# A change to a kernel

A Trainium2 kernel in Tile. Each change is traced through the code before it is run; then its result is given, and at the end why.

## The inputs

From the reference program:

~~~python
D_MODEL = 1024
BATCH = 1
SEQ = 512
DEPTH = 1
N_MEM = 256
D_MIX = D_MODEL
HEAD_DIM = 64
RET_WIDTH = D_MIX // 2
RWKV_WIDTH = D_MIX - RET_WIDTH
RET_HEADS = RET_WIDTH // HEAD_DIM
RWKV_HEADS = RWKV_WIDTH // HEAD_DIM
RET_CHUNK = 128
ROPE_BASE = 10000.0
DECAY_LORA = 64
AAA_LORA = 64
GATE_LORA = 160
RET_PROJ = 4 * RET_WIDTH
RWKV_PROJ = 3 * RWKV_WIDTH + DECAY_LORA + AAA_LORA + GATE_LORA
D_IN_PROJ = RET_PROJ + RWKV_PROJ
XATTN_HEADS = 4
XATTN_HEAD_DIM = D_MODEL // XATTN_HEADS
D_FF = 4 * D_MODEL
RMS_EPS = 1e-6
GN_EPS_RET = 1e-5
GN_EPS_RWKV = 64e-5
N_MIXERS = 4
N_HEADS_TOTAL = D_MODEL // HEAD_DIM
HPM = N_HEADS_TOTAL // N_MIXERS
GW = HPM * HEAD_DIM
MIX_WIDTH = GW * N_MIXERS
DIFF_QK_DIM = HEAD_DIM // 2
D_FF_2 = 2816
CONV_WIDTH = 3
NUM_BUCKETS = 32
MAX_EXACT = NUM_BUCKETS // 2
MAX_DISTANCE = 128
N_BIAS_HEADS = 2 * HPM
Q_BLOCK = 128
CMP_LEN = 32
CMP_STRIDE = 16
SEL_LEN = 64
N_SEL = 16
WINDOW = 512
FORCED_SCORE = 1.0e4
NEG = -1.0e30
EPS = 1e-6
def setup_inputs(seed=0):
    out = dict(first_inputs(seed))
    for name, value in second_inputs(seed + 1).items():
        if name != "x":
            out[name + "_2"] = value
    return out
def setup_inputs(seed=0):
    import zlib
    import numpy as np
    out = dict(_drawn_inputs(seed))
    spreads = {}
    factors = {'ret_gn_w': 2.909,
     'ret_gn_b': 6.914,
     'rwkv_w_up': 8.0,
     'rwkv_a0': 3.73,
     'rwkv_a_up': 3.728,
     'rwkv_k_k': 3.344,
     'rwkv_k_a': 2.977,
     'rwkv_gn_w': 3.242,
     'rwkv_gn_b': 8.0,
     'norm_xattn': 8.0,
     'norm_mem': 7.541,
     'norm_mix_g_2': 8.0,
     'norm_ffn_g_2': 8.0,
     'diff_qnorm_g_2': 8.0,
     'diff_knorm_g_2': 8.0,
     'diff_lambda_2': 24.256,
     'diff_subln_g_2': 41.865,
     'fox_qnorm_g_2': 8.0,
     'fox_knorm_g_2': 8.0,
     'fox_b_f_2': 36.571,
     'nsa_qnorm_g_2': 8.0,
     'nsa_knorm_g_2': 8.0,
     'ffn_conv_b_2': 23.691,
     'nsa_pe_2': 3.518}
    for name, (base, spread) in spreads.items():
        noise = np.random.default_rng([zlib.crc32(name.encode()), seed]).standard_normal(out[name].shape)
        drawn = base * np.exp(spread * noise) if base else spread * noise
        out[name] = __import__('jax').numpy.asarray(drawn.astype(out[name].dtype))
    for name, factor in factors.items():
        out[name] = (out[name] * factor).astype(out[name].dtype)
    return out
~~~

## The kernel

This version passes the check below. Parts that the changes do not touch are left out, as marked.

~~~python
import itertools
import math
from contextlib import ExitStack
import numpy as np
import concourse.bass as bass
import concourse.tile as tile
from concourse import mybir
F32 = mybir.dt.float32
F32R = mybir.dt.float32r
I32 = mybir.dt.int32
AF = mybir.ActivationFunctionType
OP = mybir.AluOpType
AX = mybir.AxisListType
PSUM = bass.MemoryType.PSUM
DRAM = bass.MemoryType.DRAM
S = 512
D = 1024
NT = 4
KT = 8
MEM = 256
FF = 4096
FF2 = 2816
EPS = 1e-6
LNEXP, SILU, SIGM = "natural_log_exp_and_others", "silu_and_others", "sigmoid_and_others"
SETS = {AF.Ln: (LNEXP,), AF.Exp: (LNEXP,), AF.Silu: (SILU,), AF.Sin: (SILU,), AF.Sigmoid: (SIGM,), AF.Tanh: (SIGM, SILU)}
NE = 10
PEND = 1
FI = (0, 1, 3, 4, 9, 12, 15, 17, 19, 22, 23, 24, 25, 27, 30, 32)
LA = 2
RAW2 = 1
MID = 2
ADB = 2
# ... lines 33 to 40 stand in the diff
BP = (0, 1, 2, 3)
KAPPA = math.exp(-0.5)
OFFS = 32.0 * KAPPA
SH_PERM = np.concatenate([np.arange(64) + 64 * h for j in range(4) for h in (2 * j + 1, 2 * j)])
def _cols(v):
    v = np.asarray(v).reshape(-1)
    n = -(-v.size // 128)
    out = np.zeros(n * 128, v.dtype)
    out[:v.size] = v
    return out.reshape(n, 128).T
def _rows(a):
    a = np.asarray(a)
    out = np.zeros((128, a.shape[1]), a.dtype)
    out[:a.shape[0]] = a
    return out
def _bucket(dist):
    n = np.maximum(dist, 0)
    f = np.float32
    large = 16 + (np.log(np.maximum(n, 1).astype(f) / f(16)) / f(math.log(128 / 16)) * f(16)).astype(np.int32)
    return np.where(n < 16, n, np.minimum(large, 31))
def _tables(x):
    f = np.float32
    sh = SH_PERM
    half = np.arange(128) // 64
    s, t = np.arange(128)[:, None], np.arange(128)[None]
    tm = {"norm_mix": _cols(x["norm_mix"])}
    t0, tr, t1, t2, tb = {}, {}, {}, {}, {}
    t0["ident"] = np.eye(128, dtype=f)
    t0["ones"] = np.ones((128, 128), f)
    t0["omean"] = np.full((128, 128), 1.0 / D, f)
    t0["bones"] = (half[:, None] == half[None]).astype(f)
    t0["sel32"] = np.tile(np.eye(32, dtype=f), (4, 1))
    for n in ("norm_mem", "norm_xattn", "norm_mlp", "norm_final", "norm_mix_g_2", "norm_ffn_g_2", "ada_b_2", "c_2"):
# ... lines 74 to 81 stand in the diff
    i = np.arange(128, dtype=np.float64)
    gq, gc = np.zeros((128, 4, 128)), np.zeros((128, 4))
    for h in range(8):
        r = slice(64 * (h % 2), 64 * (h % 2) + 64)
        gq[r, h // 2] = np.exp(log_g[h] * (i + 1.0))
        gc[r, h // 2] = np.exp(128.0 * log_g[h])
    tr["gq"] = gq.reshape(128, 512).astype(f)
    tr["gk"] = (np.exp(-log_g[None] * (i[:, None] + 1.0)) / 8.0).astype(f)
    tr["gc"] = gc.astype(f)
    tr["inv"] = np.broadcast_to((10000.0 ** (-np.arange(32, dtype=f) / 32)).astype(f), (128, 32))
    t1["id2"] = np.concatenate([np.eye(64), np.eye(64)]).astype(f)
    for n in ("ret_gn_w", "ret_gn_b"):
        tr[n] = _cols(x[n])
    for n in ("rwkv_gn_w", "rwkv_gn_b"):
        t1[n] = _cols(x[n])
    mu = np.asarray(x["rwkv_mu"])[0]
    t1["mu_r"] = _cols(mu[:512][sh])
    t1["mu_k"] = _cols(mu[512:1024][sh])
    t1["mu_v"] = _cols(mu[1024:1536])
    t1["mu_l"] = _cols(mu[1536:1664])
    t1["mu_g"] = _cols(mu[1664:1824])
    for n in ("w0", "a0", "k_k", "k_a"):
        t1[n] = _cols(np.asarray(x["rwkv_" + n])[0][sh])
    t1["r_k"] = _cols(np.asarray(x["rwkv_r_k"]).reshape(-1)[sh])
    t1["waup"] = np.concatenate([np.asarray(x["rwkv_w_up"])[0][:, sh], np.asarray(x["rwkv_a_up"])[0][:, sh]])
    g = np.asarray(x["rwkv_g_up"])[0]
    t1["gup0"] = g[:128]
    t1["gup1"] = _rows(g[128:])
    quarter = np.arange(128) // 32
    t2["bmean32"] = ((quarter[:, None] == quarter[None]) / 32.0).astype(f)
    d = s - np.arange(512)[None] + 384
    t2["neg"] = np.where(d < 0, f(-1e30), f(0))
    t2["negs"] = np.where(d <= 0, f(-1e30), f(0))
    dist = np.arange(512)
    tb["onehot"] = _rows((np.arange(32)[:, None] == _bucket(dist)[None]).astype(f))
# ... lines 117 to 119 left out
    t2["nsel"] = _rows(nsel.reshape(4, 512))
    t2["cvalid"] = (np.arange(128)[:, None] >= 31).astype(f)
    rep = lambda v, n: np.tile(np.asarray(v).reshape(-1), n)[:, None]
    t2["dq"], t2["dk"] = rep(x["diff_qnorm_g_2"], 4), rep(x["diff_knorm_g_2"], 4)
    t2["sub"] = rep(x["diff_subln_g_2"], 2)
    t2["fq"], t2["fk"] = rep(x["fox_qnorm_g_2"], 2), rep(x["fox_knorm_g_2"], 2)
    t2["nq"] = rep(x["nsa_qnorm_g_2"], 2)
    nk = np.asarray(x["nsa_knorm_g_2"])[0]
    t2["nkc"] = rep(nk[0], 2)
    t2["nsw"] = np.concatenate([nk[1], nk[2]])[:, None]
    t2["bf"] = _cols(x["fox_b_f_2"])
    t2["lam"] = np.broadcast_to(np.asarray(x["diff_lambda_2"]).reshape(1, 128), (128, 128))
    tb["rel"] = _rows(np.asarray(x["rel_bias_2"]))
    t2["pe"] = np.asarray(x["nsa_pe_2"])[0].transpose(0, 2, 1).reshape(128, 32)
    cw = np.asarray(x["ffn_conv_w_2"])[0]
    for i in range(3):
        t2[f"cw{i}"] = _cols(cw[i])
    t2["cb"] = _cols(x["ffn_conv_b_2"])
    return t0, tr, t1, t2, tb, tm
# ... lines 139 to 143 left out
def _weights(x):
    out = []
    def add(w, cols, rows=None):
# ... lines 147 to 149 left out
    sl = lambda o, n=256: slice(o, o + n)
# ... lines 151 to 215 left out
class _Program:
# ... lines 217 to 243 left out
        return self.tc.tile_pool(name="ps", bufs=1, space=PSUM, reuse_waits="tile")
    def bank(self, tag):
        return self.ps.tile([128, 512], F32, tag=tag, bufs=self.pbufs[tag], name=tag)
    def mmps(self):
        return self.bank("mm")
    def axps(self):
        return self.bank("ax")
    def act(self, out, in_, func=AF.Copy, **k):
        want = SETS.get(func)
        if want is None:
            return self.nc.scalar.activation(out=out, in_=in_, func=func, **k)
        if self.aset not in want:
            self.aset = want[0]
            load = self.nc.scalar.preload_act_table_set(self.aset).ins
            for x in self.aseg:
                self.after(load, x)
            self.aload, self.aseg = load, []
        i = self.nc.scalar.activation(out=out, in_=in_, func=func, **k)
        self.after(i.ins, self.aload)
        self.aseg.append(i.ins)
        return i
# ... lines 265 to 267 left out
    def tt(self, out, a, b, op, eng=None):
        return (eng or self.nc.vector).tensor_tensor(out, a, b, op=op)
# ... lines 270 to 275 left out
    def mm(self, out, lhsT, rhs, start, stop, **k):
        return self.nc.tensor.matmul(out, lhsT, rhs, start=start, stop=stop, **k)
    def tr(self, out, in_):
        n = in_.shape[0]
        return self.nc.tensor.transpose(out, in_, self.c["ident"][:n, :n])
    def split(self, hi, lo, src):
        self.act(hi, src)
        self.tt(lo, src, hi.bitcast(F32), OP.subtract)
    def half(self, src, n, i):
        t = self.wp.tile([128, 1024], F32, tag="wraw", bufs=2, name="wraw")[:, :n]
        return t, src[:, i * n:(i + 1) * n]
    def halves(self, src):
        out = []
        for i in range(2):
            t, s = self.half(src, src.shape[1] // 2, i)
# ... lines 291 to 293 left out
    def fetch(self, nk, ncol, between=None):
        nc = self.nc
        n = nk * ncol
        src = self.a["weights"][self.woff:self.woff + 128 * n].rearrange("(p c) -> p c", p=128)
        self.woff += 128 * n
        hi, lo = [self.wp.tile([128, 2048], F32R, tag=t, name=t)[:, :n] for t in ("whi", "wlo")]
        for i in range(2):
            r, s = self.half(src, n // 2, i)
            for z in range(2 if between else 1):
                m = n // 4 if between else n // 2
                c = slice(z * m, (z + 1) * m)
                d = slice(i * n // 2 + z * m, i * n // 2 + (z + 1) * m)
# ... lines 306 to 319 left out
    def gemm_t(self, acts, evac, n=512, base=0, kmajor=False, ks=None, sh=None, tag="mm", mid=None):
# ... lines 321 to 324 left out
        cols = [slice(m * 128, m * 128 + 128) for m in range(ncol // 128)]
        if kmajor:
            bias = [()] * len(cols)
            if sh is not None:
# ... lines 329 to 336 left out
                for m, c in enumerate(cols):
                    self.tr(pc[:, 2 * m:2 * m + 2], row[:, c])
# ... lines 339 to 370 left out
    def gemm_n(self, acts, evac, nt=NT, kmajor=False, tag="mm"):
        nk, ncol, hi, lo = self.chunk()
        ah, al = acts
        tok = lambda t: slice(128 * t, 128 * t + 128)
        if kmajor:
            ps = [self.axps()[:, :ncol] for _ in range(nt)]
            for k in range(nk):
                for t, o in enumerate(ps):
                    self.mm3(o, ah(k)[:, tok(t)], al(k)[:, tok(t)], hi[:, k], lo[:, k], k == 0, k == nk - 1)
            def drain(fn=evac):
                for t, o in enumerate(ps):
                    fn(t, 1, o.unsqueeze(1))
            return drain() if evac else drain
        out = []
        for g in range(0, nt, 2):
            ps = self.bank(tag)
            for i in range(2):
                t = tok(g + i)
# ... lines 389 to 409 left out
    def first_norm(self, GA, p1, pr, xp):
# ... lines 411 to 432 left out
        for n, t in zip("cs", tabs):
            v = pr.tile([128, NT, 2, 32], F32, name="scaled" + n)
            self.tt(v.rearrange("p t z e -> p t (z e)"), t.rearrange("p t z e -> p t (z e)"),
                    rc.unsqueeze(2).broadcast_to([128, NT, 64]), OP.mult)
# ... lines 437 to 448 left out
    def rope_tables(self, pr, rp):
# ... lines 450 to 455 left out
        self.tt(ang, pf.unsqueeze(2).broadcast_to([128, NT, 32]),
                self.c["inv"].unsqueeze(1).broadcast_to([128, NT, 32]), OP.mult)
# ... lines 458 to 494 left out
    def ret_half(self, u, acts, rt, tabs, rc=None, finish=None, drain=None):
        nc, c = self.nc, self.c
        cosd, sins = tabs
        qN = rt.tile([128, NT, 256], F32, tag="qN", name="qN")
        kN = rt.tile([128, NT, 256], F32, tag="kN", name="kN")
        vN = rt.tile([128, NT, 256], F32, tag="vN", name="vN")
        sg = rt.tile([128, 2, S], F32, tag="sg", name="sg")
        def rope(dst, scale):
            def evac(t0, n, ps):
                t = slice(t0, t0 + n)
                p4 = ps.rearrange("p i (h e) -> p i h e", e=64)
                t1 = rt.tile([128, 2, 4, 64], F32, tag="rope1", bufs=2, name="rope1")[:, :n]
                t2 = rt.tile([128, 2, 4, 2, 32], F32, tag="rope2", bufs=2, name="rope2")[:, :n]
                cs = cosd[:, t].rearrange("p i z e -> p i (z e)").unsqueeze(2).broadcast_to([128, n, 4, 64])
                self.tt(t1, p4, cs, OP.mult)
                for z in range(2):
                    sn = sins[:, t, z].unsqueeze(2).broadcast_to([128, n, 4, 32])
                    src = ps.rearrange("p i (h z e) -> p i h z e", z=2, e=32)[:, :, :, 1 - z]
                    self.tt(t2[:, :, :, z], src, sn, OP.mult)
                o = dst[:, t].rearrange("p i (h e) -> p i h e", e=64)
                t2f = t2.rearrange("p i h z e -> p i h (z e)")
                if scale is None:
                    self.tt(o, t1, t2f, OP.add, nc.gpsimd)
                else:
                    self.tt(t1, t1, t2f, OP.add, nc.gpsimd)
                    self.tt(o, t1, scale.broadcast_to([128, n, 4, 64]), OP.mult, nc.gpsimd)
            return evac
        def ev_v(t0, n, ps):
            if rc is None:
                self.act(vN[:, t0:t0 + n], ps)
                return
            for i in range(n):
                self.act(vN[:, t0 + i], ps[:, i], AF.Copy, scale=rc[:, t0 + i:t0 + i + 1])
        gk = c["gk"][:, 4 * u:4 * u + 4].unsqueeze(1).unsqueeze(3)
        if drain:
            drain[0](rope(qN, None))
            drain[1](rope(kN, gk))
        else:
            self.gemm_n(acts, rope(qN, None))
            self.gemm_n(acts, rope(kN, gk))
# ... lines 535 to 546 left out
        for t in range(3):
            for j in range(2):
                for h in range(2):
                    f = slice(128 * j + 64 * h, 128 * j + 64 * h + 64)
                    self.mm(kv[64 * h:64 * h + 64, t, j], kN[:, t, f], vN[:, t, f], True, True)
        R = rt.tile([128, 3, 2, 64], F32, tag="R", name="R")
        gc = c["gc"][:, 2 * u:2 * u + 2].unsqueeze(2).broadcast_to([128, 2, 64])
# ... lines 554 to 557 left out
        for j in range(2):
            jj = 2 * u + j
            f = slice(128 * j, 128 * j + 128)
            qT = rt.tile([128, S], F32, tag="qT", bufs=2, name="qT")
            kT = rt.tile([128, S], F32, tag="kT", bufs=2, name="kT")
            pq = self.axps()
            for t in range(NT):
                self.tr(pq[:, 128 * t:128 * t + 128], qN[:, t, f])
            gq = c["gq"][:, 128 * jj:128 * jj + 128].unsqueeze(1).broadcast_to([128, 4, 128])
            self.tt(qT.rearrange("p (t i) -> p t i", t=4), pq.rearrange("p (t i) -> p t i", t=4), gq, OP.mult)
            pk = self.axps()
            for t in range(NT):
                self.tr(pk[:, 128 * t:128 * t + 128], kN[:, t, f])
            self.act(kT, pk)
            sT = rt.tile([128, 2, NT, 128], F32, tag="sT", bufs=1, name="sT")
            for h in range(2):
                r = slice(64 * h, 64 * h + 64)
                sp = self.axps().rearrange("p (t i) -> p t i", t=NT)
                for t in range(NT):
                    tok = slice(128 * t, 128 * t + 128)
                    self.mm(sp[:, t], kT[r, tok], qT[r, tok], True, True)
                cm = c["causal"].unsqueeze(1).broadcast_to([128, 4, 128])
                self.tt(sT[:, h], sp, cm, OP.mult)
            yp = self.axps()
            for t in range(NT):
                tok = slice(128 * t, 128 * t + 128)
                for h in range(2):
                    r = slice(64 * h, 64 * h + 64)
                    self.mm(yp[r, tok], vN[:, t, 128 * j + 64 * h:128 * j + 64 * h + 64], sT[:, h, t], True, t == 0)
                    if t:
                        self.mm(yp[r, tok], R[r, t - 1, j], qT[r, tok], False, True)
            y = rt.tile([128, S], F32, tag="y", bufs=2, name="y")
            self.act(y, yp)
            z = self.group_norm(rt, y, 1e-5, self.hgw[:, jj:jj + 1], self.p["ret_gn_b"][:, jj:jj + 1])
# ... lines 592 to 606 left out
    def t2(self, name):
        return self.rw.tile([128, S], F32, tag="t2", bufs=self.n2, name=name)
    def tv(self, name):
        return self.rw.tile([128, S], F32, tag="tv", bufs=4, name=name)
    def t4(self, name):
        return self.rw.tile([128, 2 * S], F32, tag="t4", bufs=self.n4, name=name)
# ... lines 613 to 617 left out
    def rwkv(self, acts, GA, p1, pers, rw):
        self.p1, self.rw, self.pers = p1, rw, pers
        self.n2, self.n4 = N2, N4
# ... lines 621 to 640 left out
        for op in ORDER.split():
            if op[0] == "m":
                for _ in range(int(op[1])):
# ... lines 644 to 650 left out
            elif op[0] == "b":
                self.rwkv_b(int(op[1]))
            else:
                gens = [self.rwkv_c(int(q), st[int(q)], gl, yw) for q in op[1:]]
                while gens:
                    gens = [g for g in gens if next(g, 0)]
        for k in range(4):
            self.split(y[0][:, 4 + k], y[1][:, 4 + k], yw[k])
        return y, o, [self.gemm_t(self.acts_of(y), None, base=4 * i, ks=[4, 5, 6, 7], kmajor=True, tag=t) for i, t in enumerate(HOLD)]
    def rwkv_lora(self, acts):
        nc, p, p1 = self.nc, self.p, self.p1
        wa = p1.tile([128, S], F32, tag="wa", name="wa")
        gl = [p1.tile([128, S], F32, tag=f"gl{i}", name=f"gl{i}") for i in range(2)]
        def ev(m, ps):
            if m == 0:
                self.shift(wa, ps, "mu_l", 0)
                self.act(wa[0:64], wa[0:64], AF.Tanh)
            else:
                self.shift(gl[m - 1], ps, "mu_g", m - 1)
                self.act(gl[m - 1], gl[m - 1], AF.Sigmoid)
        self.gemm_t(acts, ev)
        self.gemm_t(acts, ev, base=2)
        both = p1.tile([128, 4128], F32, tag="lo16", name="sgwa")
        sall = both[:, :2080].rearrange("p (j c i) -> p j c i", j=4, i=65)
        aall = both[:, 2080:].rearrange("p (j s) -> p j s", s=S)
        nc.gpsimd.memset(sall[:, :, :, 0:1], 0.0)
        for j in range(4):
            f = slice(128 * j, 128 * j + 128)
            pw = self.axps()
            self.mm(pw, p["waup"][0:64, f], wa[0:64], True, True)
            self.act(sall[:, j, :, 1:], pw.rearrange("p (c i) -> p c i", i=64), AF.Sigmoid, bias=p["w0"][:, j:j + 1])
            pa = self.axps()
# ... lines 683 to 696 stand in the diff
        col = slice(j, j + 1)
        r, k = self.t2("r"), self.t2("k")
        self.gemm_t(acts, lambda m, ps: self.shift(r if m == 0 else k, ps, "mu_r" if m == 0 else "mu_k", j))
        if j % 2 == 0:
            for m in range(2):
                vs[j + m] = self.tv("v")
            self.gemm_t(acts, lambda m, ps: self.shift(vs[j + m], ps, "mu_v", j + m))
        v = vs[j]
        yield
        flat = sgw.rearrange("p c i -> p (c i)")
        nc.vector.tensor_tensor_scan(flat, c["reset"], flat, 0.0, OP.mult, OP.add)
        Pt = self.rw.tile([128, 8, 65], F32, tag="Pt", name="Pt")
        self.act(Pt, sgw, AF.Exp, scale=-KAPPA, bias=self.const(OFFS))
        Q = sgw[:, :, 1:]
        ch = lambda t: t.rearrange("p (c i) -> p c i", i=64)
        self.act(Q, Q, AF.Exp, scale=KAPPA, bias=self.const(-OFFS))
        pc = p1.tile([128, 8], F32, name=f"pc{j}")
        self.ts(pc, Pt[:, :, 64], math.exp(-OFFS))
        sq = self.t2("sq")
        self.act(sq, k, AF.Square, scale=p["k_k"][:, col])
        ss = self.axps()
        self.mm(ss, c["bones"], sq, True, True)
        rn = sq
        self.ts(rn, ss, 1e-24, None, OP.max)
        self.act(rn, rn, AF.Ln, scale=2.0 ** 30)
        self.act(rn, rn, AF.Exp, scale=-0.5, bias=self.const(15.0 * math.log(2.0)))
        kk = self.t2("kk")
        self.tt(kk, rn, rn, OP.mult)
        self.stt(kk, ss, 1e-24, kk, OP.max, OP.mult)
        self.stt(rn, kk, 3.0, rn, OP.subtract, OP.mult)
# ... lines 727 to 744 stand in the diff
        self.tt(yb[:, 1], v, bo, OP.mult)
        R = self.pers.tile([128, NT, 4, 64], F32, name=f"R{j}")
        bN = self.pers.tile([128, NT, 128], F32, name=f"bN{j}")
# ... lines 748 to 781 stand in the diff
            w = slice(64 * z, 64 * z + 64)
            for t in range(NT):
                for h in range(2):
# ... lines 785 to 799 stand in the diff
        nc = self.nc
        U = self.rw.tile([128, 2 * S], F32, tag="U", bufs=NU, name="U").rearrange("p (s t) -> p s t", s=32)
        N = self.rw.tile([128, 8, 32], F32, tag="subN", name="subN")
        src = self.tsc[j].rearrange("u b s t -> (u b) (s t)")
        for q in range(4):
            r = slice(32 * q, 32 * q + 32)
            nc.gpsimd.dma_start(U[r].rearrange("p s t -> p (s t)"), src)
        nc.gpsimd.memset(N, 0.0)
        for q in range(4):
            r = slice(32 * q, 32 * q + 32)
            nc.gpsimd.memset(N[r].rearrange("p c t -> p (c t)")[:, q:256:36], 1.0)
        for s in range(31):
            n, w = s // 4 + 1, 31 - s
            v = self.rw.tile([128, 256], F32, tag="subt", bufs=2, name="subt")[:, :n * w]
            v = v.rearrange("p (c t) -> p c t", t=w)
            eng = nc.gpsimd if j in BP else nc.vector
            self.tt(v, N[:, 0:n, s:s + 1].broadcast_to([128, n, w]),
                    U[:, s:s + 1, s + 1:32].broadcast_to([128, n, w]), OP.mult, eng)
            o = N[:, 0:n, s + 1:32]
            self.tt(o, o, v, OP.add, eng)
        dst = self.nsc[j].rearrange("u b (c q) t -> q (u b) c t", q=4)
        for q in range(4):
            nc.gpsimd.dma_start(dst[q], N[32 * q:32 * q + 32])
# ... lines 823 to 833 stand in the diff
        def blocks(M, src, dst, fin):
            for g in range(2):
                ps = self.axps().rearrange("p (t f) -> p t f", t=2)
                for t in range(2):
                    for h in range(2):
                        for z in range(2):
                            q = slice(64 * z + src, 64 * z + src + 32)
                            self.mm(ps[64 * z + dst:64 * z + dst + 32, t, 128 * h:128 * h + 128],
                                    M[q, 4 * h + 2 * g + t], Wf[q, 2 * g + t, 128 * h:128 * h + 128], True, True)
                for z in range(2):
                    q = slice(64 * z + dst, 64 * z + dst + 32)
                    fin(z, Wf[q, 2 * g:2 * g + 2], ps[q])
        def copy(z, o, ps):
            if z:
                nc.vector.tensor_copy(o, ps)
            else:
                self.act(o, ps)
        blocks(D, 0, 0, copy)
        yield 1
        blocks(to, 0, 32, lambda z, o, ps: self.tt(o, o, ps, OP.add))
        yield 1
        blocks(D, 32, 32, copy)
        yield 1
        FT = self.t2("FT").rearrange("p (z t e) -> p z t e", z=2, t=NT)
        Hs = self.t2("Hs").rearrange("p (z t e) -> p z t e", z=2, t=NT)
        pcv = pc.rearrange("p (t z) -> p z t", z=2)
        id2 = c["id2"].unsqueeze(1).broadcast_to([128, NT, 64])
        for z in range(2):
            w = slice(64 * z, 64 * z + 64)
            pf = self.axps()[:, :256].rearrange("p (t e) -> p t e", t=NT)
            for t in range(NT):
                for h in range(2):
                    self.mm(pf[64 * h:64 * h + 64, t], W[w, t, 3 * h], bN[w, t, 64 * h:64 * h + 64], True, True)
            self.tt(FT[:, z], pf, id2, OP.add)
            ph = self.axps()[:, :256].rearrange("p (t e) -> p t e", t=NT)
            for t in range(NT):
                for h in range(2):
                    self.mm(ph[64 * h:64 * h + 64, t], bN[w, t, 64 * h:64 * h + 64], W[w, t, 1 + h], True, True)
# ... lines 872 to 887 stand in the diff
        for n in range(1, 8):
            t, z = divmod(n - 1, 2)
            if n == 1:
                nc.vector.tensor_copy(Sx[:, 1], Hs[:, 0, 0])
            else:
                ps = self.axps()
                for h in range(2):
                    r = slice(64 * h, 64 * h + 64)
                    self.mm(ps[r, :64], FT[r, z, t], Sx[r, n - 1], True, True)
                self.stt(Sx[:, n], ps[:, :64], pc[:, n - 1:n], Hs[:, z, t], OP.mult, OP.add)
            for h in range(2):
                r = slice(64 * h, 64 * h + 64)
                self.mm(yi[64 - 64 * h:128 - 64 * h, 64 * n:64 * n + 64], Sx[r, n], rt[r, 64 * n:64 * n + 64], True, True)
            yield 1
        y = yb[:, 0]
        self.tt(y[:, 64:], y[:, 64:], yi[:, 64:], OP.add)
        z = self.group_norm(None, y, 64e-5, self.hgw[:, j:j + 1], p["rwkv_gn_b"][:, j:j + 1], self.t2)
        self.tt(z, z, yb[:, 1], OP.add)
        pg = self.axps()
        f = slice(128 * j, 128 * j + 128)
        self.mm(pg, p["gup0"][:, f], gl[0], True, False)
        self.mm(pg, p["gup1"][:, f], gl[1], False, True)
        yw[j] = self.tv("yw")
        self.tt(yw[j], z, pg, OP.mult)
    def mem_kv(self, GA):
        nc = self.nc
        x = self.rw.tile([128, KT, MEM], F32, name="mx")
        nc.scalar.dma_start(x, self.a["memT"].rearrange("p (k s) -> p k s", s=MEM))
        yield
        acc, sq, y, r = [t[:, z * MEM:(z + 1) * MEM] for t in (self.t2("macc"), self.t2("mr")) for z in range(2)]
        for k in range(KT):
            self.act(sq if k else acc, x[:, k], AF.Square)
# ... lines 920 to 928 left out
        yield
# ... lines 930 to 935 left out
        yield
# ... lines 937 to 940 left out
        for i in range(4):
            self.gemm_t(acts, ev_k, n=MEM, base=2 * i)
            yield
        vv = self.kvs[:, KT * MEM:].rearrange("p (t e) -> p t e", t=2)
        for i in range(4):
# ... lines 946 to 950 left out
            yield
# ... lines 952 to 956 left out
    def sumsq(self, pool, acc, k, src, scale=None, tag="sq", eng=None):
        kw = {} if scale is None else dict(scale=scale)
        if k == 0:
            self.act(acc, src, AF.Square, **kw)
        else:
            sq = pool.tile([128, S], F32, tag=tag, bufs=2, name=tag)
            self.act(sq, src, AF.Square, **kw)
            self.tt(acc, acc, sq, OP.add, eng or self.nc.gpsimd)
    def split_scaled(self, hi, lo, src, scale):
        self.act(hi, src, AF.Copy, scale=scale)
        self.stt(lo, src, scale, hi.bitcast(F32), OP.mult, OP.subtract)
# ... lines 968 to 978 left out
    def xattn(self, GA, GB, GC, xp, qp, X, h, acc):
        nc, c = self.nc, self.c
        kv = tuple(GC.tile([128, 4096], F32R, tag="GC" + z, name="GC" + z) for z in "hl")
        def reload(i):
            for z, raw in enumerate(self.halves(self.kvs[:, 2048 * i:2048 * i + 2048])):
                g = slice(2048 * i + 1024 * z, 2048 * i + 1024 * z + 1024)
                self.split(kv[0][:, g], kv[1][:, g], raw)
        kk = [t[:, :2048].rearrange("p (k s) -> p k s", s=MEM) for t in kv]
# ... lines 987 to 1006 left out
        def scores(hd, q):
            P = qp.tile([128, NT, MEM], F32, tag="xP", bufs=XPB, name="xP")
            for g in range(2):
                sp = self.axps().rearrange("p (t s) -> p t s", t=2)
                for t in range(2):
                    tok = slice(128 * (2 * g + t), 128 * (2 * g + t) + 128)
                    for e in range(2):
                        self.mm3(sp[:, t], q[0][:, e, tok], q[1][:, e, tok], kk[0][:, 2 * hd + e], kk[1][:, 2 * hd + e],
# ... lines 1015 to 1027 left out
        def values(hd, P):
            PT = [qp.tile([128, 2, S], F32R, tag="PT" + z, bufs=1, name="PT" + z) for z in "hl"]
            for m in range(2):
                pt = self.axps()
                for t in range(NT):
                    self.tr(pt[:, 128 * t:128 * t + 128], P[:, t, 128 * m:128 * m + 128])
                self.act(PT[0][:, m], pt)
                self.tt(PT[1][:, m], pt, PT[0][:, m].bitcast(F32), OP.subtract)
            for e in range(2):
                po = self.axps()
                f = slice(256 * hd + 128 * e, 256 * hd + 128 * e + 128)
# ... lines 1039 to 1102 left out
    def ada_step(self, ap, g, k):
# ... lines 1104 to 1106 left out
        src = self.a["ada"][2048 * 128 * (8 * g + k):2048 * 128 * (8 * g + k + 1)].rearrange("(p c) -> p c", p=128)
        for z in range(2):
            h = ap.tile([128, 1024], F32, tag="adw", bufs=ADB, name="adw")
            getattr(self.nc, ADQ).dma_start(h, src[:, 1024 * z:1024 * z + 1024])
# ... lines 1111 to 1115 left out
        if k == KT - 1:
# ... lines 1117 to 1125 left out
            sl = slice(16 * g, 16 * g + 16)
# ... lines 1127 to 1161 left out
        ps = self.axps()
# ... lines 1163 to 1169 left out
    def bias_tile(self, t, h):
        src = self.bsc
        ap = bass.AP(src.tensor, src.offset + 640 * h, [[1, 128], [1, 512]])
# ... lines 1173 to 1221 left out
    def weighted(self, pool, po, i, items):
        nc = self.nc
        PT = []
        for z, (P, row, v) in enumerate(items):
            pt = self.bank("pt")
            if v is None:
                self.tr(pt[0:32, 0:128], P)
                t = pool.tile([32, 128], F32, tag="PTs", bufs=2, name="PTs")
                self.act(t, pt[0:32, 0:128])
            else:
                n = 128 * (i + 1)
                for j in range(i + 1):
                    self.tr(pt[:, 128 * j:128 * j + 128], P[:, 128 * j:128 * j + 128])
# ... lines 1235 to 1240 left out
        blk = slice(128 * i, 128 * i + 128)
# ... lines 1242 to 1245 left out
        for z in range(0, len(items), 2):
            grp = list(range(z, min(z + 2, len(items))))
# ... lines 1248 to 1260 left out
    def block2_attn(self, drain, comb, x2, reload, qa):
# ... lines 1262 to 1271 left out
        def qk_chunk(n, d, gain, scale=None, drain=None):
            ts = []
            def run(kmajor=False):
                pool = qa if n == "q" else ap
                ts.extend(pool.tile([128, S], F32, tag=f"{n}{m}", bufs=2, name=f"{n}{m}") for m in range(2))
                def ev(m, ps):
                    if d:
                        self.qk_norm(qa, ps, d, gain, [(ts[m], slice(0, 128))])
# ... lines 1280 to 1294 left out
        def rows(hh, z=None):
            return slice(64 * hh, 64 * hh + 64) if z is None else slice(64 * hh + 32 * z, 64 * hh + 32 * z + 32)
# ... lines 1297 to 1299 left out
        h, ap, op, ol, fill = yield
# ... lines 1301 to 1307 left out
        def nk_run():
            def ev(m, ps):
                if m == 0:
# ... lines 1311 to 1313 left out
                    for z in range(2):
                        for e in range(2):
                            v = x[rows(z), e:]
                            src = bass.AP(v.tensor, v.offset, [list(v.ap[0]), [2, 16], [16, 31]])
                            pe = p["pe"][rows(z), e::2].unsqueeze(2).broadcast_to([64, 16, 31])
                            self.tt(kcx[rows(e), z, :, 0:31], src, pe, OP.add)
                else:
                    self.qk_norm(qa, ps, 64, g["nsw"], [
                        (ks2[0:64], slice(0, 64)), (ks2[64:128], slice(0, 64)),
                        (kw2[0:64], slice(64, 128)), (kw2[64:128], slice(64, 128))])
# ... lines 1324 to 1328 left out
        def rest_chunk():
            dv.append(ap.tile([128, NT, 256], F32, tag="v", bufs=2, name="v"))
            halves = [self.chunk() for _ in range(2)]
            for t in range(NT):
                ps = self.mmps()[:, :400]
                for k in range(KT):
                    _, _, hi, lo = halves[k // 4]
                    tok = slice(128 * t, 128 * t + 128)
                    self.mm3(ps, acts[0](k)[:, tok], acts[1](k)[:, tok], hi[:, k % 4], lo[:, k % 4], k == 0, k == KT - 1)
# ... lines 1338 to 1384 left out
        def n_units():
            vs, vw = heads_of(rest, 0)(0), heads_of(rest, 64)(0)
            for m in range(2):
                st = {}
                for i in range(NT):
                    def s1(m=m, i=i, st=st):
# ... lines 1391 to 1402 left out
                        gv = gate[:, i].rearrange("p (b h) -> p b h", b=3)[:, :, 2 * m:2 * m + 2]
                        fac = [lambda sm: self.tt(sm[:, 0:6].rearrange("p (b h) -> p b h", b=3),
                                                  sm[:, 0:6].rearrange("p (b h) -> p b h", b=3), gv, OP.mult)]
                        if i == 0:
                            fac.append(lambda sm: self.tt(sm[:, 0:2], sm[:, 0:2], c["cvalid"].broadcast_to([128, 2]), OP.mult))
# ... lines 1408 to 1411 left out
                    def s2(m=m, i=i, st=st):
# ... lines 1413 to 1415 left out
                        full = lambda e: bass.AP(e.tensor, e.offset, [list(e.ap[0]), [1, 32]])
# ... lines 1417 to 1421 left out
                    yield s1, s2
        dk, dk_run = qk_chunk("k", 32, g["dk"])
        db = {}
        def d_units():
            db["t"] = bias_set(0)
            for m in range(2):
                st = {}
                for i in range(NT):
# ... lines 1430 to 1442 left out
                    def s2(m=m, i=i, st=st):
# ... lines 1444 to 1448 left out
                        if i == NT - 1:
                            self.qk_norm(qa, st["po"], 64, g["sub"], [(o[:, m], slice(0, 128))])
                    yield s1, s2
# ... lines 1452 to 1456 left out
        def f_setup():
# ... lines 1458 to 1467 left out
            nc.vector.tensor_tensor_scan(cum, c["ones"][0:4, 0:1].broadcast_to([4, S]), fl, 0.0, OP.mult, OP.add)
            pq = self.axps()
            for t in range(NT):
                self.tr(pq[:, 4 * t:4 * t + 4], cum[:, 128 * t:128 * t + 128])
            self.act(cq.rearrange("p t h -> p (t h)"), pq[:, :16])
        def f_units():
            for m in range(2):
                st = {}
                for i in range(NT):
# ... lines 1477 to 1502 left out
                    yield s1, s2
        sv, sv_run = v_chunk()
        def s_units():
            for m in range(2):
                st = {}
                for i in range(NT):
                    def s1(m=m, i=i, st=st):
                        n = 128 * (i + 1)
                        E = []
                        for hh in range(2):
# ... lines 1513 to 1521 left out
                            nc.vector.tensor_tensor_scan(a[:, ::-1], c["ones"][:, 0:1].broadcast_to([128, n]),
# ... lines 1523 to 1535 left out
                    yield s1, s2
# ... lines 1537 to 1560 left out
        yield
# ... lines 1562 to 1579 left out
                        else:
                            self.tt(x[:, 2:], ps, r, OP.mult)
                            self.act(x[:, 2:], x[:, 2:], AF.Identity, bias=b)
                        t = fp.tile([128, S], F32, tag="ft", bufs=2, name="ft")
                        self.ts(t, x[:, 0:S], p["cw0"][:, f:f + 1], p["cb"][:, f:f + 1])
                        self.stt(t, x[:, 1:S + 1], p["cw1"][:, f:f + 1], t, OP.mult, OP.add)
                        self.stt(t, x[:, 2:S + 2], p["cw2"][:, f:f + 1], t, OP.mult, OP.add)
                        self.act(t, t, AF.Silu)
                        st["t"] = t
                    else:
                        t = st["t"]
                        if b is None:
                            self.tt(t, t, ps, OP.mult)
                        else:
                            v = fp.tile([128, S], F32, tag="ft", bufs=2, name="fv")
                            self.tt(v, ps, r, OP.mult)
                            self.stt(t, v, b, t, OP.add, OP.mult)
                        self.split(u[0][:, i], u[1][:, i], t)
                if f < RAW2:
                    drain[f](ev)
                else:
                    self.gemm_t(acts, ev, kmajor=f == RAW2)
                f += 1
            gt = self.mods(5)
            def ev2(m, ps):
                x = X[:, m]
                self.stt(x, ps, gt[:, m:m + 1], x, OP.mult, OP.add)
                if g == 2:
                    nc.sync.dma_start(out[:, m * S:(m + 1) * S], x)
            for i in range(4):
                self.gemm_t(self.acts_of(u), ev2, base=2 * i)
    def run(self, plan, out):
        nc, tc = self.nc, self.tc
# ... lines 1613 to 1619 stand in the diff
        left = lambda n: tc.tile_pool(name=n, bufs=1, reuse_waits="tile")
        x3 = lambda ap: ap.rearrange("p (k s) -> p k s", s=S)
        pps = ExitStack()
        self.ps = pps.enter_context(self.psum(mm=3, ax=5))
        ga, xs = ExitStack(), ExitStack()
        GA = ga.enter_context(left("GA"))
        with right("p1") as p1:
            with right("pr") as pr:
                with right("xin") as xp, right("ret") as rt:
                    acts, tabs, scaled, rc, finish, drain = self.first_norm(GA, p1, pr, xp)
                    self.hgw = pr.tile([128, 4], F32, name="hgwr")
                    self.ts(self.hgw, self.p["ret_gn_w"], -0.5)
                    acts = self.ret_half(0, acts, rt, scaled, rc, finish, drain)
                    self.load_tables(p1, 2)
                    self.ret_half(1, acts, rt, tabs)
            self.hgw = p1.tile([128, 4], F32, name="hgw")
            self.ts(self.hgw, self.p["rwkv_gn_w"], -0.5)
            with right("pers") as pers, right("rw") as rw:
                y, o, drain = self.rwkv(acts, GA, p1, pers, rw)
                self.ada_setup()
            X = xs.enter_context(left("X")).tile([128, KT, S], F32, name="X")
            GB = xs.enter_context(left("GB"))
            xp = xs.enter_context(left("xp"))
            h, acc = self.out_proj(GB, xp, y, o, X, drain)
        gb = ExitStack()
        p2 = gb.enter_context(right("p2"))
        with right("bv") as bp:
            self.bias_tables(bp)
        with right("GC") as GC:
            with right("qp") as qp:
                h, acc = self.xattn(GA, GB, GC, xp, qp, X, h, acc)
            self.load_tables(p2, 3)
            with right("mp") as mp:
# ... lines 1653 to 1660 left out
        self.ps = pps.enter_context(self.psum(mm=2, ax=3, pt=2, po=1))
# ... lines 1662 to 1682 left out
        with left("at") as ap:
# ... lines 1684 to 1735 left out
def kernel(**inputs):
# ... lines 1737 to 1746 left out
    arrays["weights"] = np.concatenate([a.reshape(-1) for a, _ in chunks])
# ... lines 1748 to 1759 left out
    with tile.TileContext(nc) as tc, ExitStack() as ctx:
        _Program(tc, ctx, a, offs).run([p for _, p in chunks], out)
# ... lines 1762 to 1764 left out
~~~

## The check

Each version is built for the chip and then run in the instruction-level simulator with its race detector on. The run must end, and the outputs must be finite and agree with the reference within bounds. A version can fail by a data race, a semaphore race, a deadlock, NaN or inf, wrong values, a read of memory that it has not written, or a refusal by the build. The simulator fills memory that was never written with NaN and refuses most reads of bytes that still belong to an earlier tile. Tile gives a tile its slot at its first write; tiles of one tag take their slots in the order in which the code first writes them, while other ready work may be reordered; a deadlock over slots is found when the kernel is built. The race detector takes semaphore waits and drains, with what follows from them, as order. Queue order serves between TensorE's matmuls and transposes, except in the row-tile case below; on another engine it does not order a compute instruction's write after an earlier compute instruction's read, whatever the distance. It also counts as data races, when nothing orders them, two engines on one PSUM bank and 32-partition quadrant, reads included; two matmuls from different row tiles of one tiling mode into one bank and quadrant; and two Pool instructions in which different Q7 cores both read or both write the same 16 partitions, the cores being counted from each operand's start partition. A wait on an engine's compute instruction covers its earlier compute instructions. Most reads of SBUF or PSUM bytes last written under another tensor's name are refused, padding included.

## Change 1, to the kernel above

~~~diff
--- before.py
+++ after.py
@@ -33,8 +33,8 @@
 ADQ = "scalar"
 HOLD = (("mm", "mm", "mm", "ax"), ("ax", "ax"))
 MID2 = 2
-N2 = 6
-N4 = 5
+N2 = 8
+N4 = 4
 NU = 1
 XPB = 2
 ORDER = "m1 a0 m1 a0 a0 b0 a1 a1 a1 b1 a2 a2 a3 a2 b2 a3 a3 b3 c0 c1 c2 c3 m9 Y"
@@ -74,8 +74,8 @@
         t0[n] = _cols(x[n])
     t0["bmean"] = (t0["bones"] / 64.0).astype(f)
     t1["bswap"] = (half[:, None] != half[None]).astype(f)
-    t1["strict"] = ((s < t) & (s // 64 == t // 64)).astype(f)
-    t1["incl"] = ((s <= t) & (s // 64 == t // 64)).astype(f)
+    t1["strict"] = (s % 64 < t)[:, :64].astype(f)
+    t1["incl"] = (s % 64 <= t)[:, :64].astype(f)
     tr["causal"] = (s <= t).astype(f)
     t1["reset"] = np.broadcast_to((np.arange(520) % 65 > 0).astype(f), (128, 520))
     log_g = np.log(1.0 - 2.0 ** (-5.0 - np.arange(8, dtype=np.float64)))
@@ -683,14 +683,14 @@
             self.mm(pa, p["waup"][64:128, f], wa[64:128], True, True)
             self.act(aall[:, j], pa, AF.Sigmoid, bias=p["a0"][:, j:j + 1])
         return (sall, aall), gl
-    def heads_mm(self, lhs, rhs, mask, out):
-        ps = [self.axps().rearrange("p (t i) -> p t i", t=NT) for _ in range(2)]
+    def heads_mm(self, kb, rhs, mask, out):
         for h in range(2):
+            ps = self.axps().rearrange("p (n i) -> p n i", i=64)
             r = slice(64 * h, 64 * h + 64)
-            for t in range(NT):
-                tok = slice(128 * t, 128 * t + 128)
-                self.mm(ps[h][:, t], lhs[r, tok], rhs[r, tok], True, True)
-            self.tt(out[:, h], ps[h], self.c[mask].unsqueeze(1).broadcast_to([128, NT, 128]), OP.mult)
+            for n in range(8):
+                self.mm(ps[:, n], kb[r, 128 * n:128 * n + 128], rhs[r, 64 * n:64 * n + 64], True, True)
+            o = out[:, 4 * h:4 * h + 4].rearrange("p u z i -> p (u z) i")
+            self.tt(o, ps, self.c[mask].unsqueeze(1).broadcast_to([128, 8, 64]), OP.mult)
     def rwkv_a(self, j, acts, lo, vs):
         nc, c, p, p1 = self.nc, self.c, self.p, self.p1
         sgw, aa = lo[0][:, j], lo[1][:, j]
@@ -727,18 +727,20 @@
         self.stt(kk, k, self.hkk[:, col], rn, OP.mult, OP.mult)
         at = self.t2("at")
         self.tt(ch(at), ch(kk), Pt[:, :, 0:64], OP.mult)
-        br = self.t4("br").rearrange("p (b s) -> p b s", s=S)
-        bh, rt = br[:, 0], br[:, 1]
+        kb = self.t4("kb")
+        kh, bh = [bass.AP(kb.tensor, kb.offset + 64 * w, [list(kb.ap[0]), [256, NT], [192 - 128 * w, 2], [1, 64]])
+                  for w in range(2)]
+        rt = self.t2("rt")
+        cz = lambda t: t.rearrange("p (t z) i -> p t z i", z=2)
         self.stt(kk, kk, -1.0, aa, OP.mult, OP.mult)
-        self.tt(ch(bh), ch(kk), Q, OP.mult)
+        self.tt(bh, cz(ch(kk)), cz(Q), OP.mult)
         kp = self.t2("kp")
         self.ts(kp, aa, p["k_a"][:, col], self.omu["k_a"][:, col])
         self.tt(kp, k, kp, OP.mult)
         self.tt(ch(rt), ch(r), Pt[:, :, 1:65], OP.mult)
         yb = self.t4("yb").rearrange("p (b s) -> p b s", s=S)
         self.stt(yb[:, 1], r, p["r_k"][:, col], kp, OP.mult, OP.mult)
-        kh = kp
-        self.tt(ch(kh), ch(kp), Q, OP.mult)
+        self.tt(kh, cz(ch(kp)), cz(Q), OP.mult)
         yield
         bo = self.axps()
         self.mm(bo, c["bswap"], yb[:, 1], True, True)
@@ -748,34 +750,39 @@
         to = self.pers.tile([128, 8, 32], F32, name=f"to{j}")
         kN = self.t2("kN").rearrange("p (t f) -> p t f", t=NT)
         vN = self.t2("vN").rearrange("p (t f) -> p t f", t=NT)
-        h4 = lambda t: t.rearrange("p (h t i) -> p h t i", h=2, t=NT)
+        u4 = lambda t: t.rearrange("p (u z i) -> p u z i", z=2, i=64)
+        swap = lambda z: slice(64 - 64 * z, 128 - 64 * z)
+        same = lambda z: slice(64 * z, 64 * z + 64)
         def trans(src, dst):
             ps = self.axps().rearrange("p (t f) -> p t f", t=NT)
             for t in range(NT):
-                self.tr(ps[:, t], src[:, 128 * t:128 * t + 128])
+                self.tr(ps[:, t], src(t))
             dst(ps)
-        tb = self.t4("tb")
-        self.heads_mm(bh, at, "strict", h4(tb))
-        tu = tb.rearrange("p (u i) -> p u i", u=8)
-        for b in range(4):
-            q = slice(32 * b, 32 * b + 32)
-            nc.sync.dma_start(self.tsc[j, :, b].rearrange("u s t -> s u t"), tu[q, :, 32 * b:32 * b + 32])
+        tok = lambda x: (lambda t: x[:, 128 * t:128 * t + 128])
+        tb = u4(self.t4("tb"))
+        self.heads_mm(kb, at, "strict", tb)
         for z in range(2):
-            q = slice(64 * z, 64 * z + 32)
-            self.act(to[q], tu[q, :, 64 * z + 32:64 * z + 64])
-        trans(v, lambda ps: self.act(vN, ps))
-        gm = h4(self.t4("gm"))
-        self.heads_mm(kh, at, "strict", gm)
+            for b in range(2):
+                q = slice(64 - 64 * z + 32 * b, 96 - 64 * z + 32 * b)
+                nc.sync.dma_start(self.tsc[j, :, 2 * z + b].rearrange("u s t -> s u t"),
+                                  tb[q, :, z, 32 * b:32 * b + 32])
+            self.act(to[64 * z:64 * z + 32], tb[64 - 64 * z:96 - 64 * z, :, z, 32:64])
+        trans(tok(v), lambda ps: self.act(vN, ps))
         gv = self.axps().rearrange("p (t f) -> p t f", t=NT)
         for t in range(NT):
             for h in range(2):
-                self.mm(gv[:, t, 64 * h:64 * h + 64], gm[:, h, t], vN[:, t, 64 - 64 * h:128 - 64 * h], True, True)
+                for z in range(2):
+                    self.mm(gv[same(z), t, 64 * h:64 * h + 64], tb[same(z), 4 * h + t, z],
+                            vN[same(z), t, 64 - 64 * h:128 - 64 * h], True, True)
         self.act(R[:, :, 1:3].rearrange("p t z e -> p t (z e)"), gv)
-        trans(at, lambda ps: self.act(
+        trans(tok(at), lambda ps: self.act(
             R.rearrange("p t z e -> p t (z e)")[:, :, 0:256].rearrange("p t (z e) -> p t z e", e=64)[:, :, 0:4:3],
             ps.rearrange("p t (z e) -> p t z e", e=64)))
-        trans(bh, lambda ps: self.act(bN, ps))
-        trans(kh, lambda ps: self.act(kN, ps))
+        for z in range(2):
+            def place(ps, z=z):
+                self.act(bN[same(z)], ps[swap(z)])
+                self.act(kN[same(z)], ps[same(z)])
+            trans(lambda t, z=z: kb[:, 256 * t + 128 * z:256 * t + 128 * z + 128], place)
         h2 = self.pers.tile([128, 2, NT, 64], F32, name=f"h2{j}")
         for z in range(2):
             ps = self.axps()[:, :256].rearrange("p (t e) -> p t e", t=NT)
@@ -785,15 +792,17 @@
                     self.mm(ps[64 * h:64 * h + 64, t], kN[w, t, 64 * h:64 * h + 64],
                             vN[w, t, 64 - 64 * h:128 - 64 * h], True, True)
             self.act(h2[:, z], ps)
-        qk = h4(self.t4("qk"))
-        self.heads_mm(kh, rt, "incl", qk)
-        yq = self.axps()
-        for t in range(NT):
-            for h in range(2):
-                self.mm(yq[64 - 64 * h:128 - 64 * h, 128 * t:128 * t + 128],
-                        vN[:, t, 64 - 64 * h:128 - 64 * h], qk[:, h, t], True, True)
-        self.act(yb[:, 0], yq)
-        nc.sync.dma_start(self.brs[j], br)
+        qk = u4(self.t4("qk"))
+        self.heads_mm(kb, rt, "incl", qk)
+        for z in range(2):
+            yq = self.axps()[:, :256].rearrange("p (t i) -> p t i", t=NT)
+            for t in range(NT):
+                for h in range(2):
+                    self.mm(yq[swap(h), t], vN[same(z), t, 64 - 64 * h:128 - 64 * h], qk[same(z), 4 * h + t, z], True, True)
+            self.act(cz(ch(yb[:, 0]))[:, :, z], yq)
+        nc.sync.dma_start(self.rts[j], rt)
+        for z in range(2):
+            nc.sync.dma_start(self.qbs[j, same(z)], qk[swap(z), :, z])
         nc.sync.dma_start(self.ybs[j], yb)
         yield dict(R=R, bN=bN, h2=h2, pc=pc, to=to)
     def rwkv_b(self, j):
@@ -823,11 +832,12 @@
     def rwkv_c(self, j, st, gl, yw):
         nc, c, p = self.nc, self.c, self.p
         W, bN, h2, pc, to = st["R"], st["bN"], st["h2"], st["pc"], st["to"]
-        br = self.t4("cbr").rearrange("p (b s) -> p b s", s=S)
+        rt = self.t2("crt")
+        Qb = self.t2("Qb").rearrange("p (u i) -> p u i", i=64)
         yb = self.t4("cyb").rearrange("p (b s) -> p b s", s=S)
-        nc.sync.dma_start(br, self.brs[j])
+        nc.sync.dma_start(rt, self.rts[j])
+        nc.sync.dma_start(Qb, self.qbs[j])
         nc.sync.dma_start(yb, self.ybs[j])
-        bh, rt = br[:, 0], br[:, 1]
         D = self.rw.tile([128, 8, 32], F32, tag="D", bufs=2, name="D")
         nc.gpsimd.dma_start(D, self.nsc[j].rearrange("u b s t -> (b s) u t"))
         Wf = W.rearrange("p t z e -> p t (z e)")
@@ -872,16 +882,17 @@
             self.tt(Hs[:, z], h2[:, z], ph, OP.add)
             self.tt(Hs[:, z], Hs[:, z], pcv[:, z].unsqueeze(2).broadcast_to([128, NT, 64]), OP.mult)
         yield 1
-        Qb = self.t4("Qb").rearrange("p (h t i) -> p h t i", h=2, t=NT)
-        self.heads_mm(bh, rt, "incl", Qb)
-        yield 1
-        for h in range(2):
-            pe = self.axps()
-            for t in range(NT):
-                self.mm(pe[:, 128 * t:128 * t + 128], Wf[:, t, 128 * h:128 * h + 128], Qb[:, h, t], True, True)
-            k, v = slice(64 * h, 64 * h + 64), slice(64 - 64 * h, 128 - 64 * h)
-            self.tt(rt[k], rt[k], pe[k], OP.add)
-            self.tt(yb[v, 0], yb[v, 0], pe[v], OP.add)
+        cz = lambda t: t.rearrange("p (t z i) -> p t z i", z=2, i=64)
+        for z in range(2):
+            w = slice(64 * z, 64 * z + 64)
+            pe = self.axps().rearrange("p (h t i) -> p h t i", h=2, t=NT)
+            for h in range(2):
+                for t in range(NT):
+                    self.mm(pe[:, h, t], Wf[w, t, 128 * h:128 * h + 128], Qb[w, 4 * h + t], True, True)
+            for h in range(2):
+                for o, r in ((rt, slice(64 * h, 64 * h + 64)), (yb[:, 0], slice(64 - 64 * h, 128 - 64 * h))):
+                    o = cz(o)[r, :, z]
+                    self.tt(o, o, pe[r, h], OP.add)
         yield 1
         Sx = self.t2("Sx").rearrange("p (n e) -> p n e", n=8)
         yi = self.axps()
@@ -1613,7 +1624,7 @@
         self.plan = list(plan)
         d = lambda n, s: self.dr.tile(s, F32, name=n)
         self.tsc, self.nsc = d("tsc", [4, 8, 4, 32, 32]), d("nsc", [4, 8, 4, 32, 32])
-        self.brs, self.ybs = d("brs", [4, 128, 2, S]), d("ybs", [4, 128, 2, S])
+        self.rts, self.qbs, self.ybs = d("rts", [4, 128, S]), d("qbs", [4, 128, 8, 64]), d("ybs", [4, 128, 2, S])
         self.kvs, self.xs, self.yrs = d("kvs", [128, 4096]), d("xs", [128, 4096]), d("yrs", [128, 2048])
         self.bsc = d("bsc", [8, 640])
         right = lambda n: tc.tile_pool(name=n, bufs=1, side="right", reuse_waits="tile")
~~~

### Trace

1. The hunks, in order.
- `N2` 6 to 8, `N4` 5 to 4: tags `t2` (2 KiB slots) and `t4` (4 KiB slots); 32 KiB in total before and after.
- Masks `strict` and `incl` become [128, 64].
- `heads_mm`: one `ax` bank per head, eight matmuls of 64 columns.
- `rwkv_a`: `kb` (t4) packs `kh` and `bh`; `rt` becomes a `t2` tile.
- `tb` serves `tsc`, `to` and `gv`; `gm` goes; `gv` is split by `z`; `place` fills `bN` and `kN`.
- `yq` is split by `z`; new stores to `rts`, `qbs`.
- `rwkv_c` loads `crt`, `Qb`; its `heads_mm` goes; `pe` is split by `z`.
- DRAM tiles `rts`, `qbs` replace `brs`.

2. Layout of `kb`. For w=0 (`kh`) the offset is 256t + 192z + i: columns 0-63 and 192-255 at t=0. For w=1 (`bh`) it is 64 + 256t + 64z + i: columns 64-127 and 128-191. At t=3, `kh` z=1 ends at 768+255 = 1023. All 1024 columns are written once. Chunk n=2t+z occupies 128n..128n+127: [kh|bh] for z=0, [bh|kh] for z=1. The later steps stay inside the row, and each operand has three free dims.

3. `heads_mm`. Output partitions `same(z)` hold kh·rhs and `swap(z)` hold bh·rhs. `s % 64 < t` over 64 columns masks both halves. `(u z)` with u=t gives n=2t+z, matching `ps[:, n]`. Could row tiles meet here? h=0 reads rows 0-63 and h=1 rows 64-127, but `ps = self.axps()` stands inside the h loop, so each row tile has its own tile, and a reused slot waits for its reader.

4. `tsc` and `to`. Old block index 2z+b, bh rows 64z+32b, columns 64z+32b. New: for z=0, b=1, q = 96..127 = `swap(0)` upper half, columns 32:64 of chunk z. It matches. `to[0:32]` takes `tb[64:96, :, 0, 32:64]` and `to[64:96]` takes `tb[0:32, :, 1, 32:64]`: bh rows 0-31, columns 32-63 of the chunk, as before. Both starts are multiples of 32.

5. `gv`. The matmul is `gv[same(z), t, 64h:64h+64]` from `tb[same(z), 4h+t, z]` and `vN[same(z), ...]`. z=0 uses row tile 0 and writes partitions 0-63; z=1 uses row tile 64 and writes partitions 64-127. One bank, different row tiles, but quadrants 0-1 against 2-3, so the bank-and-quadrant condition is not met. Each write is its own start-stop group, so cleared bits do no harm. All of the bank is written before the `act`.

6. `place`. The transpose of chunk (t, z) puts token rows on partitions. For z=0 kh lands on 0-63 and bh on 64-127, for z=1 the reverse. `bN[same(z)] = ps[swap(z)]` and `kN[same(z)] = ps[same(z)]` follow that. Both readers are ScalarE, so no two engines read the bank. The two z trips fill all 128 partitions of `bN` and `kN`.

7. `yq`. Each z takes its own `axps()`, rows `same(z)` only, outputs on `swap(h)`. One row tile per bank. `cz(ch(yb[:, 0]))[:, :, z]` is [128, 4, 64] like `yq`; both z trips precede the `ybs` store.

8. `qbs`. `qbs[j, same(z)]` takes `qk[swap(z), :, z]`, the bh·rt block [64, 8, 64]. Both halves are written, so `Qb[w, 4h+t]` with w=`same(z)` is the old diagonal block. The stores and the load name the same pool tile, which Tile tracks.

9. `pe` in `rwkv_c`. A new bank per z, rows `w` only, size 2·4·64 = 512 columns. Each matmul writes 128 partitions by 64 columns. For h=0, `Wf[:, t, 0:128]` gives `rt` rows 0-63 and `yb` rows 64-127, as in the old `k`, `v`. The adds have one SBUF and one PSUM input on VectorE only. `cz` on `yb[:, 0]` is [128, 512] split as 4·2·64.

10. Slots of `t4`, four of them. `rwkv_a` takes `kb`, `yb`, `tb`, `qk`: four, where the old code held five at most. `tb` is dead after `gv` and the `tsc` stores. In `ORDER`, `a3` (first phase) sits between the second and third `a2`; the first phase ends at the `yield` after `v = vs[j]` and takes no `t4`. The first phases of `a0` and `a1` likewise. Pair j+1 needs slots that pair j frees at its final stores, which depend on nothing later. `rwkv_c` takes only `cyb`.

11. Slots of `t2`, eight. Second phase of pair j: `r`, `k`, `sq`, `kk`, `at`, `rt`, `kp` = 7. For j=2, `a3` then adds `r`, `k`; by then `sq`, `kk`, `r`, `k`, `kp` of pair 2 have had their last read (`kp` dies at the `kh` write now). Live: `at`, `rt`, `r3`, `k3`, `vN` = 5; `at` is dead before `kN` is written. If slots rotate strictly, the order sq(1), kk(2), at(3), rt(4), kp(5), r3(6), k3(7), vN(8), kN(9) has kN reuse the slot of `sq`, dead. Next: sq3(10) reuses `kk`, kk3(11) `at`, at3(12) `rt` of pair 2 (freed at the `rts` store), rt3(13) `kp`, kp3(14) would reuse r3(6). `r3` is last read by `stt(yb[:, 1], r, ..., kp, ...)`, which needs kp3. Under strict rotation that would be a cycle.

12. Does the old code tell which policy holds? With six slots: sq, kk, at, kp, r3(5), k3(6), vN(7), kN(8), sq3(9), kk3(10), at3(11) would reuse r3(5), while `ch(rt)` reads `r` later on the same VectorE queue but independent of `at`; kp3(12) would reuse k3(6), yet `tt(kp, k, kp)` reads both at once. That is an unbreakable cycle under strict rotation, and that version passes. So slots come from a free pool, and the count of live tiles decides. Peak for pair 3: r3, k3, sq3, kk3, at3, rt3, kp3 = 7, at most 8.

13. `rwkv_c`: `crt`, `Qb`, `FT`, `Hs`, `Sx` = 5, and `Qb` dies before `Sx`. `group_norm` takes `t2` tiles after `FT`, `Hs`, `Sx`, `crt` are dead; its lines are left out. `mem_kv` holds `macc` and `mr` in the two leading `m1` steps; the lines ending their use are left out, and even held they meet 6 tiles at most, since `sq` dies before `at` is written. Tags are first written in code order, so early loads of `crt` for the next pair cannot pass `Sx` of the present one.

14. Space: the two tags total 32 KiB as before; the masks shrink by 256 bytes each. The `ax` tag has 5 banks and the new code holds one or two at a time.

15. Weighing. Layouts, masks and indices agree with the old computation, every new read has its writer, and the slot counts fit. The riskiest new access is `gv`, two row tiles in one bank, closed by `gv[same(z), ...]` keeping them on separate quadrants. The version is forecast to pass.

Verdict before the run: it passes the check (chance of passing: 80 in 100).

### Result

The version passed the check.

## Why change 1 passed

A near version failed with a data race:

~~~text
PsumBankConflict: PSUM bank conflict (core 0): PE WRITE(ax_1889) and the earlier PE WRITE(ax_1889) both use PSUM bank 1, partitions 64-95, and nothing orders them: the earlier instruction is PE instruction #1163 and engine PE is only synchronized with PE instructions through #1154. PSUM collision: two Tensor Engine matmuls from different row tiles (stationary operands at SBUF partitions 0 and 64, tiling mode 64x64) write the same PSUM bank quadrant (partitions 64-127 and 64-127) without ordering. The PE array runs different row tiles of one tiling mode concurrently; on trn2 this is NRT error 1004 (PSUM_COLLISION) at 4 or more fp32 columns per matmul and silently wrong sums at 1-2 columns.
[cut]
~~~

From that version to this one:

~~~diff
--- before.py
+++ after.py
@@ -795,12 +795,10 @@
         qk = u4(self.t4("qk"))
         self.heads_mm(kb, rt, "incl", qk)
-        yq = self.axps()
-        for t in range(NT):
-            for h in range(2):
-                for z in range(2):
-                    n = 128 * t + 64 * z
-                    self.mm(yq[swap(h), n:n + 64], vN[same(z), t, 64 - 64 * h:128 - 64 * h], qk[same(z), 4 * h + t, z],
-                            True, True)
-        self.act(yb[:, 0], yq)
+        for z in range(2):
+            yq = self.axps()[:, :256].rearrange("p (t i) -> p t i", t=NT)
+            for t in range(NT):
+                for h in range(2):
+                    self.mm(yq[swap(h), t], vN[same(z), t, 64 - 64 * h:128 - 64 * h], qk[same(z), 4 * h + t, z], True, True)
+            self.act(cz(ch(yb[:, 0]))[:, :, z], yq)
         nc.sync.dma_start(self.rts[j], rt)
         for z in range(2):
@@ -885,14 +883,15 @@
             self.tt(Hs[:, z], Hs[:, z], pcv[:, z].unsqueeze(2).broadcast_to([128, NT, 64]), OP.mult)
         yield 1
-        for h in range(2):
-            pe = self.axps()
-            for t in range(NT):
-                for z in range(2):
-                    w = slice(64 * z, 64 * z + 64)
-                    n = 128 * t + 64 * z
-                    self.mm(pe[:, n:n + 64], Wf[w, t, 128 * h:128 * h + 128], Qb[w, 4 * h + t], True, True)
-            k, v = slice(64 * h, 64 * h + 64), slice(64 - 64 * h, 128 - 64 * h)
-            self.tt(rt[k], rt[k], pe[k], OP.add)
-            self.tt(yb[v, 0], yb[v, 0], pe[v], OP.add)
+        cz = lambda t: t.rearrange("p (t z i) -> p t z i", z=2, i=64)
+        for z in range(2):
+            w = slice(64 * z, 64 * z + 64)
+            pe = self.axps().rearrange("p (h t i) -> p h t i", h=2, t=NT)
+            for h in range(2):
+                for t in range(NT):
+                    self.mm(pe[:, h, t], Wf[w, t, 128 * h:128 * h + 128], Qb[w, 4 * h + t], True, True)
+            for h in range(2):
+                for o, r in ((rt, slice(64 * h, 64 * h + 64)), (yb[:, 0], slice(64 - 64 * h, 128 - 64 * h))):
+                    o = cz(o)[r, :, z]
+                    self.tt(o, o, pe[r, h], OP.add)
         yield 1
         Sx = self.t2("Sx").rearrange("p (n e) -> p n e", n=8)
~~~

The change cuts each contraction to 64 rows, so `z` now selects a TensorE row tile (stationary operand at partition 0 or 64). The deciding rule is in the message and in the Trainium skill, "PSUM — Partial Sum Buffer": two matmuls from different row tiles of one tiling mode collide in one bank and quadrant, whatever their columns, and queue order does not separate them.

The near version took one `yq = self.axps()` and ran `z` innermost. For h=0 both trips wrote `yq[swap(h), n:n + 64]`, partitions 64-127, from `vN[same(z), ...]` at partitions 0 and 64. That fits the message (64x64, "partitions 64-127 and 64-127"), so `yq` is likely the pair. This version puts `self.axps()` inside `for z in range(2)`, one row tile per PSUM tile.

The near version's `pe[:, n:n + 64]` had the same pattern over 128 partitions; no message shows it, and `pe` is now taken per `z` too.

`gv` keeps both row tiles in one bank, separated by `gv[same(z), ...]`: partitions 0-63 against 64-127. The check accepts that. The same skill page also quotes AWS as barring different row tiles from one bank altogether, which is wider than the message's quadrant rule; `gv` on the chip is not run.

The trace in hindsight. Steps 7 and 9 decided it: one bank per `z`. Step 15 ranked `gv` riskiest; the near run points to `yq`.

Step 11 is false in "rt(4), kp(5)": `self.ts(kp, aa, ...)` precedes the write of `ch(rt)`, so kp(4), rt(5), kp3(13), and rt3(14) would reuse r3(6), still a cycle under rotation. Step 12's "Peak for pair 3 ... = 7" overcounts: in code order `sq` and `kk` are dead before `kp` is written, and `k` is dead after `self.tt(kp, k, kp, OP.mult)`, before `rt` is written, so at most 4 are live at once. Step 13 is loose on `macc` and `mr`: the first `m1` ends at the `yield` before they are taken, so only the second takes them.

Step 10 rested on the left-out `shift`, step 13 on left-out lines of `group_norm` and `mem_kv`, step 12 on an inferred free pool. The pass settles that 8 and 4 slots suffice.

To carry over. When a change splits a matmul's contraction into 64-row halves, list for each PSUM tile the start partition of the stationary operand and the output quadrants of every matmul. Different row tiles of one tiling mode must not write the same bank and quadrant without a wait or an explicit drain between them, even at disjoint columns; separate PSUM tiles avoid it, and so do separate quadrants, as in `gv`.
